# A change to a kernel

A Trainium2 kernel in raw Bass. Each change is traced through the code before it is run; then its result is given, and at the end why.

## The inputs

From the reference program:

~~~python
D_MODEL = 1024
BATCH = 1
SEQ = 256
DEPTH = 2
MEM_LEN = 256
BLK = 128
ROPE_THETA = 10000.0
EPS = 1e-6
NEG_INF = -1e30
A_HEADS = 8
A_KV_HEADS = 2
A_HEAD_DIM = 64
A_WINDOW = 128
B_HEADS = 8
B_Q_RANK = 256
B_KV_RANK = 128
B_NOPE = 64
B_ROPE = 32
B_V = 64
M_HEADS = 4
M_HEAD_DIM = 128
D_FF = 3584
N_EXPERTS = 8
TOP_K = 2
N_BRANCHES = 3
BRANCH_WIDTH = 512
IN_SIZES = (A_HEADS * A_HEAD_DIM,
            A_KV_HEADS * A_HEAD_DIM,
            A_KV_HEADS * A_HEAD_DIM,
            B_Q_RANK,
            B_KV_RANK,
            B_ROPE,
            M_HEADS * M_HEAD_DIM,
            N_BRANCHES * D_MODEL)
IN_WIDTH = 512 + 128 + 128 + 256 + 128 + 32 + 512 + 3 * 1024
kernel_name = "hybrid_gated_swa_mla_mem_moe_encoder"
_drawn_inputs = setup_inputs
def setup_inputs(seed: int = 0) -> dict:
    key = jax.random.key(seed)
    ks = jax.random.split(key, 24)
    n_dense = (DEPTH + 1) // 2
    n_moe = DEPTH // 2
    def w(k, shape, fan_in):
        return jax.random.normal(k, shape, jnp.float32) * (fan_in ** -0.5)
    def gain(k, shape):
        return 1.0 + 0.02 * jax.random.normal(k, shape, jnp.float32)
    x = jax.random.normal(ks[0], (BATCH, SEQ, D_MODEL), jnp.float32)
    mem = jax.random.normal(ks[1], (BATCH, MEM_LEN, D_MODEL), jnp.float32)
    positions = (jax.random.randint(ks[2], (BATCH, 1), 0, SEQ, dtype=jnp.int32)
                 + jnp.arange(SEQ, dtype=jnp.int32)[None, :])
    return {
        "x": x,
        "mem": mem,
        "positions": positions,
        "g_mix": gain(ks[3], (DEPTH, D_MODEL)),
        "w_in": w(ks[4], (DEPTH, D_MODEL, IN_WIDTH), D_MODEL),
        "g_q_lat": gain(ks[5], (DEPTH, B_Q_RANK)),
        "w_uq": w(ks[6], (DEPTH, B_Q_RANK, B_HEADS * (B_NOPE + B_ROPE)), B_Q_RANK),
        "g_kv_lat": gain(ks[7], (DEPTH, B_KV_RANK)),
        "w_ukv": w(ks[8], (DEPTH, B_KV_RANK, B_HEADS * (B_NOPE + B_V)), B_KV_RANK),
        "sink": 0.5 * jax.random.normal(ks[9], (DEPTH, A_HEADS), jnp.float32),
        "w_mem_kv": w(ks[10], (DEPTH, D_MODEL, 2 * M_HEADS * M_HEAD_DIM), D_MODEL),
        "w_branch": w(ks[11], (DEPTH, N_BRANCHES, BRANCH_WIDTH, D_MODEL), BRANCH_WIDTH),
        "w_out": w(ks[12], (DEPTH, D_MODEL, D_MODEL), D_MODEL),
        "g_ffn": gain(ks[13], (DEPTH, D_MODEL)),
        "w_gate_dense": w(ks[14], (n_dense, D_MODEL, D_FF), D_MODEL),
        "w_up_dense": w(ks[15], (n_dense, D_MODEL, D_FF), D_MODEL),
        "w_down_dense": w(ks[16], (n_dense, D_FF, D_MODEL), D_FF),
        "w_router": w(ks[17], (n_moe, D_MODEL, N_EXPERTS), D_MODEL),
        "w_gate_exp": w(ks[18], (n_moe, N_EXPERTS, D_MODEL, D_FF), D_MODEL),
        "w_up_exp": w(ks[19], (n_moe, N_EXPERTS, D_MODEL, D_FF), D_MODEL),
        "w_down_exp": w(ks[20], (n_moe, N_EXPERTS, D_FF, D_MODEL), D_FF),
        "g_mem": gain(ks[21], (D_MODEL,)),
        "g_final": gain(ks[22], (D_MODEL,)),
    }
def setup_inputs(seed=0):
    import zlib
    import numpy as np
    out = dict(_drawn_inputs(seed))
    spreads = {}
    factors = {'g_mix': 8.0,
     'g_q_lat': 8.0,
     'g_kv_lat': 3.746,
     'sink': 8.0,
     'g_mem': 8.0,
     'g_final': 7.991,
     'g_ffn': 3.373}
    for name, (base, spread) in spreads.items():
        noise = np.random.default_rng([zlib.crc32(name.encode()), seed]).standard_normal(out[name].shape)
        drawn = base * np.exp(spread * noise) if base else spread * noise
        out[name] = __import__('jax').numpy.asarray(drawn.astype(out[name].dtype))
    for name, factor in factors.items():
        out[name] = (out[name] * factor).astype(out[name].dtype)
    return out
~~~

## The kernel

This version passes the check below. Parts that the changes do not touch are left out, as marked.

~~~python
import math
from contextlib import ExitStack
import concourse.bass as bass
from concourse import mybir
F32 = mybir.dt.float32
F32R = mybir.dt.float32r
I32 = mybir.dt.int32
U32 = mybir.dt.uint32
ALU = mybir.AluOpType
ACT = mybir.ActivationFunctionType
AX = mybir.AxisListType
P = 128
TOK = 256
NT = TOK // P
D = 1024
KD = D // P
# ... lines 17 to 22 left out
D_FF = 3584
FF_GROUP = 512
GROUPS = D_FF // FF_GROUP
EXPERTS = 8
SLOTS = 128
# ... lines 28 to 38 left out
DEEP = 21
# ... lines 40 to 45 stand in the diff
assert PAIR_CHUNKS % RAW == 0 and PAIR_CHUNKS % SPLIT == 0
# ... lines 47 to 51 left out
class Tally:
    def __init__(self):
        self.count = {}
        self.events = {}
        self.body = None
    def add(self, name, key, n=1):
        self.count[name] = self.count.get(name, 0) + n
        self.events[name, key] = [self.count[name], 0, 1]
        if self.body is not None:
            self.body.append((name, key))
# ... lines 62 to 65 left out
        for name, key in self.body:
# ... lines 67 to 70 left out
    def after(self, name, key, it=0):
        base, per, _ = self.events[name, key]
        return base + it * per
    def last(self, name, key):
        base, per, times = self.events[name, key]
        return base + (times - 1) * per
    def before(self, name, key, it=0):
# ... lines 78 to 80 left out
def mixer_chunks(l):
    return ([("qa", l, c) for c in range(4)] + [("kvcq", l, c) for c in range(4)]
            + [("ckvkr", l, c) for c in range(2)] + [("qm", l, c) for c in range(4)]
            + [("uq", l, c) for c in range(2)] + [("ukv", l, 0)]
# ... lines 85 to 95 stand in the diff
    return [(tag, "D", g, c) for c in range(4)]
def build_tally():
    tl = Tally()
    areas, full_by, free_by, prior, latest = {}, {}, {}, {}, {}
    def psum(key, area, full=None, free=None):
        areas[key] = area
        if full is None:
            full = (f"psum_full{area}", key)
            tl.add(*full)
        if free is None:
            free = (f"psum_free{area}", key)
            tl.add(*free)
        full_by[key], free_by[key] = full, free
        prior[key], latest[area] = latest.get(area), key
    def split(key, area, full=None):
        psum(key, area, full)
        tl.add("hi_copied", key)
    tiles, experts_from = {}, [0]
    def chunks(keys):
        for key in keys:
# ... lines 116 to 139 left out
    for l in range(DEPTH):
# ... lines 141 to 163 left out
        for step in attention_steps():
# ... lines 165 to 213 left out
        else:
# ... lines 215 to 221 left out
            for half in range(2):
                areas["gather", half] = 3
                tl.add("hi_copied", ("gathered", "first", half))
                tl.add("psum_free3", ("gathered", "first", half))
# ... lines 226 to 259 stand in the diff
    return [("A", j) for j in range(4)] + [("B", j) for j in range(4)] + [("M", j) for j in range(2)]
def y_place(u):
    kind, j = attention_units()[u]
    return {"A": (j, 1), "B": (4 + j, 1), "M": (8 + 2 * j, 2)}[kind]
def attention_steps():
    gates = [(g, c) for g in range(6) for c in range(4)]
    n = len(attention_units())
    steps = []
    for u in range(n + 2):
        step = []
# ... lines 270 to 282 left out
def trunk_kernel(nc, A, inv_freq, out):
    tl, areas, full_by, free_by, prior, tiles = build_tally()
    units = attention_units()
    with ExitStack() as ctx:
        def sem(name):
            return ctx.enter_context(nc.semaphore(name))
        def sb_in(scope):
            def tensor(name, shape, dt=F32):
                line = 128 if math.prod(shape[1:]) >= 128 else 16
                return scope.enter_context(nc.sbuf_tensor(name, shape, dt, align_bytes=line))
            return tensor
        sb = sb_in(ctx)
# ... lines 295 to 303 left out
        ident = sb("ident", [P, P])
# ... lines 305 to 315 left out
        power = sb("power", [P, 4])
# ... lines 317 to 329 left out
        sb = sb_in(trunk)
# ... lines 331 to 333 left out
        normed = gates[:, 0:8, :].rearrange("p (t a) n -> p t (a n)", t=NT)
# ... lines 335 to 337 left out
        sb = sb_in(mixer)
# ... lines 339 to 341 left out
        sb = sb_in(attn)
# ... lines 343 to 354 left out
        sb = sb_in(rows)
# ... lines 356 to 360 left out
        sb = sb_in(attn)
# ... lines 362 to 369 left out
        sb = sb_in(mixing)
# ... lines 371 to 376 left out
        sb = sb_in(ffn)
# ... lines 378 to 385 left out
        mem_spill = [nc.dram_tensor(f"mem_spill{i}", (P, KD * TOK), F32, kind="Internal").ap() for i in range(2)]
        mixer.close()
        trunk.close()
        moe = ExitStack()
# ... lines 390 to 396 stand in the diff
        raw += [kM[:, l, :, :].rearrange("p h n -> p (h n)") for l in range(DEPTH)]
        raw += [vM[:, l, :, :].rearrange("p t n -> p (t n)") for l in range(DEPTH)]
        raw += in_gates + in_rows
# ... lines 400 to 412 stand in the diff
        logitsT = sb("logitsT", [EXPERTS, TOK])
        logits = sb("logits", [P, NT, EXPERTS])
# ... lines 415 to 420 left out
        hot = sb("hot", [P, 2, NT, EXPERTS])
# ... lines 422 to 429 stand in the diff
        slot_w = sb("slot_w", [P, 1])
        moe.close()
        ps = [ctx.enter_context(nc.psum_tensor(f"ps{a}", [P, CHUNK], F32)) for a in range(4)]
# ... lines 433 to 437 left out
        psum_full = [sem(f"psum_full{a}") for a in range(4)]
        psum_free = [sem(f"psum_free{a}") for a in range(4)]
        hi_copied = sem("hi_copied")
# ... lines 441 to 449 left out
        routing_constants = sem("routing_constants")
# ... lines 451 to 453 left out
        norm_done = sem("norm_done")
# ... lines 455 to 472 left out
        x_added = sem("x_added")
        silu_done = sem("silu_done")
        act_ready = sem("act_ready")
# ... lines 476 to 486 left out
        turns_ready = sem("turns_ready")
# ... lines 488 to 493 stand in the diff
                    "turns_ready": turns_ready, "x_added": x_added, "hT_split": hT_split}
        for a in range(4):
            counters[f"psum_full{a}"], counters[f"psum_free{a}"] = psum_full[a], psum_free[a]
        def wait_full(eng, key, it=0):
            name, event = full_by[key]
            eng.wait_ge(counters[name], tl.after(name, event, it))
# ... lines 500 to 503 left out
        def wait_free_in_loop(eng, key, it):
            a = areas[key]
            eng.wait_ge(psum_free[a], tl.before(f"psum_free{a}", key, it))
        def wait_read(eng, key, it=0):
            name, event = free_by[key]
            eng.wait_ge(counters[name], tl.after(name, event, it))
        def gathered_by(turn, half, name="psum_full3"):
            per_turn = tl.events[name, ("gathered", "next", half)][1]
            return turn * per_turn + tl.after(name, ("gathered", "first", half))
        def area(key):
            return ps[areas[key]]
        def chunk_no(key, it=0):
            return tl.before("chunk", key, it)
# ... lines 517 to 531 left out
        def chunk_source(key, it=0):
# ... lines 533 to 544 left out
            if kind == "uq":
                _, l, c = key
# ... lines 547 to 549 left out
            if kind == "gate":
                _, l, g, c = key
                n0 = COL_GATES + 512 * g
                return w_in[l, :, 2 * c:2 * c + 2, n0:n0 + 512]
            if kind == "branch":
                _, l, h, i, c = key
                return w_branch[l, i, :, 2 * c:2 * c + 2, 512 * h:512 * h + 512]
            if kind == "out":
                _, l, n, c = key
                return w_out[l, :, 2 * c:2 * c + 2, 512 * n:512 * n + 512]
            _, which, g, c = key
# ... lines 561 to 568 stand in the diff
                if which == "D":
# ... lines 570 to 574 left out
        def chunk_view(key, tile):
            kind = key[0]
            if kind == "ckvkr":
# ... lines 578 to 584 stand in the diff
            return {"ckvkr": 4 * (KV_RANK + B_ROPE), "uq": B_HEADS * B_QK}.get(key[0], CHUNK)
        opening = mem_chunks("memk", 0) + mem_chunks("memv", 0)
        late_k, late_v = mem_chunks("memk", 1), mem_chunks("memv", 1)
# ... lines 588 to 594 stand in the diff
        @block.sync
        def _(sp):
            def load(key, it=0, weights_of=None):
# ... lines 598 to 600 left out
                src = chunk_source(key, it if weights_of is None else weights_of)
                sp.dma_start(chunk_view(key, raw[tile(key)]), src).then_inc(chunk_loaded[tile(key)], 16)
            for t in range(NT):
                sp.dma_start(normed[:, t, :], A["mem"][0, P * t:P * (t + 1)]).then_inc(mem_loaded[t], 16)
# ... lines 605 to 650 left out
        def _(pool):
# ... lines 652 to 676 left out
            nc.gpsimd.affine_select(out=mask[:, 0, P:], in_=mask[:, 0, P:], compare_op=ALU.is_ge, fill=MASKED,
                                    base=0, pattern=[[-1, P]], channel_multiplier=1).then_inc(constants, 1)
            nc.gpsimd.affine_select(out=mask[:, 1, 0:P], in_=mask[:, 1, 0:P], compare_op=ALU.is_ge, fill=MASKED,
                                    base=0, pattern=[[1, P]], channel_multiplier=-1).then_inc(constants, 1)
            load_gain(1, A["g_mix"][0])
            for l in range(DEPTH):
                rstd_of(2 * l + 1)
                load_gain(2 * l + 2, A["g_ffn"][l])
                pool.wait_ge(chunk_used, tl.after("chunk", ("qa", l, 3)))
# ... lines 686 to 693 left out
                    nc.gpsimd.memset(zeros[:, :].bitcast(F32), 0.0).then_inc(zeros_ready, 1)
# ... lines 695 to 701 stand in the diff
                                   allow_small_or_imprecise_dtypes=True).then_inc(routing_constants, 1)
# ... lines 703 to 708 stand in the diff
            s = nc.scalar
            def hi_of(key, it=0):
                n = slot(key)
                w = chunk_width(key)
                loads, loads_per_turn, _ = tl.events[f"loaded{tile(key)}", key]
                eng.wait_ge(chunk_loaded[tile(key)], 16 * loads + it * (16 * loads_per_turn))
                if not isinstance(it, int) or n >= SPLIT:
                    eng.wait_ge(chunk_used, chunk_no(key, it) - SPLIT + 1)
                s.activation(whi[n % SPLIT][:, 0:w], raw[tile(key)][:, 0:w], ACT.Copy).then_inc(chunk_hi, 1)
            def copy_hi(key, dst, src, it=0):
                wait_full(eng, key, it)
                s.activation(dst, src, ACT.Copy).then_inc(hi_copied, 1)
# ... lines 721 to 922 left out
            s.activation(normed_hi[:, :, :], normed, ACT.Copy).then_inc(normed_hi_ready, 1)
            copy_out(("router",), logitsT[:, :], ps[2][0:EXPERTS, 0:TOK])
            eng.wait_ge(diff_ready, 1)
            s.activation(pair_e[:, :], pair_d[:, :], ACT.Exp).then_inc(ratio_ready, 1)
            eng.wait_ge(turns_ready, 1)
            turns = s.value_load(turns_i[0:1, 0:1], min_val=EXPERTS, max_val=2 * EXPERTS)
            def gathered_hi(turn):
                for half in range(2):
                    eng.wait_ge(psum_full[3], gathered_by(turn, half))
                    s.activation(xg_hi[:, 4 * half:4 * (half + 1), :].rearrange("p k n -> p (k n)"),
                                 ps[3][:, 512 * half:512 * (half + 1)], ACT.Copy).then_inc(hi_copied, 1)
            def turn_starts(turn):
                for key in moe_loop[0:AHEAD]:
                    hi_of(key, turn)
            s.activation(silu_m[:, 0:1], meansq[:, 0:1], ACT.Silu)
            turn_starts(0)
            gathered_hi(0)
            with s.Fori(0, turns) as e:
                done_m = [AHEAD]
                def upto(n):
                    for key in moe_loop[done_m[0]:n]:
# ... lines 944 to 972 stand in the diff
                cols = slice(512 * half, 512 * (half + 1))
                s.activation(y_out_hi[:, cols], ps[2][:, cols], ACT.Copy, scale=slot_w[:, 0:1]).then_inc(y_copied, 1)
            for t in range(NT):
                eng.wait_ge(x_added, tl.after("x_added", ("scatter", t), turns))
# ... lines 977 to 979 left out
        def _(eng):
            v = nc.vector
            steps = [0]
            def step(ins):
                steps[0] += 1
                ins.then_inc(dve_step, 1)
                eng.wait_ge(dve_step, steps[0])
# ... lines 987 to 992 left out
            def rest(key, lo, src, hi, it=0):
                eng.wait_ge(hi_copied, tl.after("hi_copied", key, it))
                v.tensor_tensor(lo, src, hi.bitcast(F32), ALU.subtract).then_inc(psum_free[areas[key]], 1)
# ... lines 996 to 1079 left out
            for l in range(DEPTH):
# ... lines 1081 to 1256 left out
                if l == 0:
# ... lines 1258 to 1291 left out
                    def add_down(t, half):
                        wait_full(eng, ("down", t, half))
                        cols = slice(512 * half, 512 * (half + 1))
                        v.tensor_tensor(x[:, t, cols], ps[2 + t][:, cols], x[:, t, cols], ALU.add).then_inc(x_added, 1)
# ... lines 1296 to 1301 left out
                        add_down(1, half)
# ... lines 1303 to 1309 stand in the diff
            step(v.max(top8[:, 1, :], logits[:, 1, :]))
# ... lines 1311 to 1318 left out
            v.tensor_tensor(routed[:, :, :], hot[:, 0, :, :], hot[:, 1, :, :], ALU.add).then_inc(masks_ready, 1)
# ... lines 1320 to 1330 left out
            step(v.tensor_tensor(both, both, routed[:, :, :].rearrange("p t e -> p (t e)"), ALU.mult))
            for turn in range(2):
# ... lines 1333 to 1339 stand in the diff
                ins = v.tensor_scalar(onehot_next[:, t, :], iotaS[:, :], cur_next[:, t:t + 1], None, ALU.is_equal)
            ins.then_inc(routed_sem, 1)
            step(v.tensor_scalar(turns_f[:, :], most[:, :], SLOTS + 0.5, float(EXPERTS), ALU.is_gt, ALU.mult))
            step(v.tensor_scalar(turns_f[:, :], turns_f[:, :], float(EXPERTS), None, ALU.add))
            v.tensor_copy(turns_i[:, :], turns_f[:, :]).then_inc(turns_ready, 1)
            for t in range(NT):
                v.tensor_copy(back[:, P * t:P * (t + 1)], ones[:, :])
            eng.wait_ge(turns_ready, 1)
            turns = v.value_load(turns_i[0:1, 0:1], min_val=EXPERTS, max_val=2 * EXPERTS)
            def slots_of(e):
                v.tensor_copy(cur_next[:, :], route[:, bass.ds(e, 1), :].rearrange("p a b -> p (a b)")).then_inc(picked, 1)
                eng.wait_ge(picked, e)
                for t in range(NT):
                    ins = v.tensor_scalar(onehot_next[:, t, :], iotaS[:, :], cur_next[:, t:t + 1], None, ALU.is_equal)
                ins.then_inc(routed_sem, 1)
            def gathered_lo(turn):
                for half in range(2):
                    part = slice(4 * half, 4 * (half + 1))
                    eng.wait_ge(hi_copied, gathered_by(turn, half, "hi_copied"))
                    v.tensor_tensor(xg_lo[:, part, :].rearrange("p k n -> p (k n)"), ps[3][:, 512 * half:512 * (half + 1)],
                                    xg_hi[:, part, :].rearrange("p k n -> p (k n)").bitcast(F32),
                                    ALU.subtract).then_inc(psum_free[3], 1)
            def y_rest(cols):
                v.scalar_tensor_tensor(y_out_lo[:, cols], ps[2][:, cols], slot_w[:, 0:1], y_out_hi[:, cols].bitcast(F32),
                                       ALU.mult, ALU.subtract).then_inc(y_split, 1)
            def add_scattered(e):
                for t in range(NT):
                    key = ("scatter", t)
                    wait_full(eng, key, e)
                    v.tensor_tensor(x[:, t, :], area(key)[:, :], x[:, t, :], ALU.add).then_inc(x_added, 1)
# ... lines 1370 to 1377 stand in the diff
                    for key in moe_loop[done_m[0]:n]:
                        lo_of(key, e)
                    done_m[0] = max(done_m[0], n)
                def moe_product(g):
# ... lines 1382 to 1411 stand in the diff
                y_rest(slice(512 * half, 512 * (half + 1)))
            add_scattered(turns)
            norm(5, x, x)
        @block.tensor
        def _(pe):
            mm = nc.tensor.matmul
            def three(o, w_hi, w_lo, a_hi, a_lo, start, stop, stationary):
                for i, (w, a) in enumerate(((w_hi, a_hi), (w_hi, a_lo), (w_lo, a_hi))):
                    lhsT, rhs = (w, a) if stationary else (a, w)
                    ins = mm(o, lhsT, rhs, start=start and i == 0, stop=stop and i == 2, skip_group_check=True)
                return ins
            def wait_chunk(key, it=0):
                pe.wait_ge(chunk_split, chunk_no(key, it) + 1)
                n = slot(key) % SPLIT
                return whi[n], wlo[n]
# ... lines 1427 to 1434 left out
            def moving_chunk(key, a_hi, a_lo, outs, blocks, width, first, last, it=0):
                hi, lo = wait_chunk(key, it)
                for kk in range(blocks):
                    w = slice(width * kk, width * (kk + 1))
                    for t, o in enumerate(outs):
                        ins = three(o, hi[:, w], lo[:, w], a_hi(kk, t), a_lo(kk, t),
                                    first and kk == 0, last and kk == blocks - 1, False)
                return ins
            def used(ins):
                ins.then_inc(chunk_used, 1)
# ... lines 1445 to 1741 left out
            def gather():
                for k in range(KD):
                    for t in range(NT):
                        for i, part in enumerate((normed_hi, normed_lo)):
                            ins = mm(ps[3][:, SLOTS * k:SLOTS * (k + 1)], part[:, t, P * k:P * (k + 1)],
                                     onehot_next[:, t, :], start=t == 0 and i == 0, stop=t == NT - 1 and i == 1)
                    if k % (KD // 2) == KD // 2 - 1:
                        ins.then_inc(psum_full[3], 1)
            def scatter(e, in_halves=False):
                pe.wait_ge(y_split, e + 1)
                for t in range(NT):
                    for half in range(2):
                        if in_halves and t == 0 and half == 1:
                            pe.wait_ge(y_split, e + 2)
                        w = slice(512 * half, 512 * (half + 1))
                        for i, part in enumerate((y_out_hi, y_out_lo)):
                            ins = mm(area(("scatter", t))[:, w], back[:, P * t:P * (t + 1)], part[:, w], start=i == 0, stop=i == 1)
                    ins.then_inc(psum_full[areas["scatter", t]], 1)
            keep_busy(8)
# ... lines 1761 to 1766 stand in the diff
            with nc.tensor.Fori(0, turns) as e:
                pe.wait_ge(psum_free[3], gathered_by(e, 0, "psum_free3"))
                def transposed_act(g):
# ... lines 1770 to 1817 stand in the diff
          "w_up_exp", "w_down_exp", "g_mem", "g_final"]
# ... lines 1819 to 1837 left out
~~~

## The check

Each version is built for the chip and then run in the instruction-level simulator with its race detector on. The run must end, and the outputs must be finite and agree with the reference within bounds. A version can fail by a data race, a semaphore race, a deadlock, NaN or inf, wrong values, a read of memory that it has not written, or a refusal by the build. The simulator fills memory that was never written with NaN and refuses most reads of bytes that still belong to an earlier tile. The race detector takes semaphore waits and drains, with what follows from them, as order. Queue order serves between TensorE's matmuls and transposes, except in the row-tile case below; on another engine it does not order a compute instruction's write after an earlier compute instruction's read, whatever the distance. It also counts as data races, when nothing orders them, two engines on one PSUM bank and 32-partition quadrant, reads included; two matmuls from different row tiles of one tiling mode into one bank and quadrant; and two Pool instructions in which different Q7 cores both read or both write the same 16 partitions, the cores being counted from each operand's start partition. A wait on an engine's compute instruction covers its earlier compute instructions. Most reads of SBUF or PSUM bytes last written under another tensor's name are refused, padding included.

## Change 1, to the kernel above

~~~diff
--- before.py
+++ after.py
@@ -40,6 +40,8 @@
 LATE = 3
 SPLIT = 4
 AHEAD = 2
+WIDE = 3
+ROWS_SPLIT = 4
 FFN_CHUNKS = 3 * GROUPS * 4
 PAIR_CHUNKS = 24
 assert FFN_CHUNKS % DEEP == 0 and FFN_CHUNKS % SPLIT == 0
@@ -85,11 +87,6 @@
             + [("gate", l, g, c) for g in range(6) for c in range(4)]
             + [("branch", l, h, i, c) for h in range(2) for i in range(BRANCHES) for c in range(2)]
             + [("out", l, n, c) for part in range(2) for n in range(2) for c in (2 * part, 2 * part + 1)])
-def group_order():
-    steps = [("GU", 0)]
-    for g in range(1, GROUPS):
-        steps += [("GU", g), ("D", g - 1)]
-    return steps + [("D", GROUPS - 1)]
 def group_chunks(tag, kind, g):
     if kind == "GU":
         return [(tag, "G", g, c) for c in range(4)] + [(tag, "U", g, c) for c in range(4)]
@@ -226,34 +223,39 @@
             experts_from[0] = tl.count["chunk"]
             tl.enter_loop()
             tl.add("routed", "onehot_next")
-            for kind, g in group_order():
-                last_chunk = chunks(group_chunks("moe", kind, g))
-                if kind == "GU":
-                    tl.add("silu_done", ("moe", g))
-                    tl.add("act_ready", ("moe", g))
-                    psum(("moe", "GU", g), 0, last_chunk, ("act_ready", ("moe", g)))
-                    if g == 0:
-                        for t in range(NT):
-                            tl.add("x_added", ("scatter", t))
-                            psum(("scatter", t), (3, 2)[t], free=("x_added", ("scatter", t)))
-                        split(("moe", "T", 0), 1)
-                elif g + 1 < GROUPS:
-                    split(("moe", "T", g + 1), 1)
-            for half in range(2):
-                tl.add("psum_full3", ("gathered", "next", half))
-                tl.add("hi_copied", ("gathered", "next", half))
-                tl.add("psum_free3", ("gathered", "next", half))
+            for which, s in expert_order():
+                last_chunk = chunks(expert_chunks(which, s))
+                if which == "G":
+                    tl.add("silu_done", ("moe", s))
+                    psum(("moe", "G", s), 0, last_chunk, ("silu_done", ("moe", s)))
+                elif which == "U":
+                    tl.add("act_ready", ("moe", s))
+                    psum(("moe", "U", s), 1, last_chunk, ("act_ready", ("moe", s)))
+                if (which, s) == ("G", 0):
+                    for t in range(NT):
+                        tl.add("x_added", ("scatter", t))
+                        psum(("scatter", t), (3, 2)[t], free=("x_added", ("scatter", t)))
+                if (which, s) == ("U", WIDE):
+                    for half in range(2):
+                        tl.add("psum_full3", ("gathered", "next", half))
+                        tl.add("hi_copied", ("gathered", "next", half))
+                        tl.add("psum_free3", ("gathered", "next", half))
+                done = {("G", 1): 0, ("D", 0): 1, ("D", 1): 2, ("D", 2): 3}
+                if (which, s) in done:
+                    split(("moe", "T", done[which, s]), 3)
             tl.leave_loop(EXPERTS)
     return tl, areas, full_by, free_by, prior, tiles
 def dense_pair():
     return [("pair", "GU", 1), ("pair", "D", 0), ("pair", "GU", 2), ("pair", "D", 1)]
-def before_silu(g):
-    return order_index("GU", g) + 8 + SPLIT - 1
-def before_split(g):
-    return order_index("GU", 0) + 8 + SPLIT if g == 0 else order_index("D", g - 1) + 4 + SPLIT - 1
-def order_index(kind, g):
-    steps = group_order()
-    return sum(8 if k == "GU" else 4 for k, _ in steps[:steps.index((kind, g))])
+def expert_order():
+    return [("G", 0), ("U", 0), ("G", 1), ("U", 1), ("D", 0), ("G", 2), ("U", 2), ("D", 1),
+            ("G", 3), ("U", 3), ("D", 2), ("D", 3)]
+def expert_chunks(which, s):
+    return [("moe", which, s, c) for c in range(8 if s < WIDE else 4)]
+def through(which, s, c=None):
+    steps = expert_order()
+    n = sum(len(expert_chunks(*step)) for step in steps[:steps.index((which, s))])
+    return n + (len(expert_chunks(which, s)) if c is None else c + 1) + SPLIT - 1
 def gate_order():
     return [2 * i + h for h in range(2) for i in range(BRANCHES)]
 def attention_units():
@@ -390,7 +392,8 @@
         sb = sb_in(moe)
         in_rows = [sb(f"raw{i}", [P, CHUNK]) for i in range(DEEP - LATE, DEEP)]
         y_out_hi = sb("y_out_hi", [P, D], F32R)
-        normed_lo = sb("normed_lo", [P, NT, D], F32R)
+        held = sb("held", [P, NT, D])
+        x_rows = held[:, 0, :]
         normed_hi = sb("normed_hi", [P, NT, D], F32R)
         in_gates = [sb(f"raw{i}", [P, CHUNK]) for i in range(DEEP - LATE - 2, DEEP - LATE)]
         raw += [sb(f"raw{i}", [P, CHUNK]) for i in range(RAW, RAW + 6)]
@@ -400,13 +403,18 @@
         assert len(raw) == DEEP
         xg_hi = sb("xg_hi", [P, KD, SLOTS], F32R)
         xg_lo = sb("xg_lo", [P, KD, SLOTS], F32R)
-        actm_hi = [sb(f"actm_hi{i}", [P, 4, SLOTS], F32R) for i in range(2)]
-        actm_lo = [sb(f"actm_lo{i}", [P, 4, SLOTS], F32R) for i in range(2)]
+        gathering = ExitStack()
+        normed_lo = sb_in(gathering)("normed_lo", [P, NT, D], F32R)
+        gathering.close()
+        actm_hi = [sb(f"actm_hi{i}", [P, j, SLOTS], F32R) for i, j in enumerate((8, 4))]
+        actm_lo = [sb(f"actm_lo{i}", [P, j, SLOTS], F32R) for i, j in enumerate((8, 4))]
+        normed_rows = nc.dram_tensor("normed_rows", (TOK, D), F32, kind="Internal").ap()
         y_out_lo = sb("y_out_lo", [P, D], F32R)
         back = sb("back", [P, TOK], F32R)
+        back_next = sb("back_next", [P, TOK], F32R)
         onehot_next = sb("onehot_next", [P, NT, SLOTS], F32R)
-        silu_m = sb("silu_m", [P, FF_GROUP])
-        act_m = sb("act_m", [P, FF_GROUP])
+        silu_m = sb("silu_m", [P, 2 * FF_GROUP])
+        act_m = sb("act_m", [P, 2 * FF_GROUP])
         earlier = sb("earlier", [P, P])
         ones = sb("ones", [P, P])
         iotaS = sb("iotaS", [P, SLOTS])
@@ -422,8 +430,12 @@
         routed = sb("routed", [P, NT, EXPERTS])
         route_w = sb("route_w", [P, NT, EXPERTS])
         iota8 = sb("iota8", [P, EXPERTS])
-        route = sb("route", [P, 2 * EXPERTS + 1, 4])
-        cur_next = sb("cur_next", [P, 4])
+        route = sb("route", [P, 2 * EXPERTS + 1, 8])
+        cur_next = sb("cur_next", [P, 8])
+        token = sb("token", [P, NT])
+        row_index = sb("row_index", [P, 1], U32)
+        pool_scratch = sb("pool_scratch", [P, 1])
+        slot_w_next = sb("slot_w_next", [P, 1])
         most = sb("most", [P, 1])
         turns_f = sb("turns_f", [P, 1])
         turns_i = sb("turns_i", [P, 1], I32)
@@ -488,6 +500,10 @@
         picked = sem("picked")
         routed_sem = sem("routed")
         back_full = sem("back_full")
+        back_copied = sem("back_copied")
+        row_index_ready = sem("row_index_ready")
+        rows_stored = sem("rows_stored")
+        rows_in = sem("rows_in")
         stored = sem("stored")
         counters = {"chunk": chunk_used, "qa_ready": qa_ready, "k_ready": k_ready, "qb_copied": qb_copied,
                     "exp_done": exp_done, "silu_done": silu_done, "act_ready": act_ready,
@@ -561,8 +577,10 @@
             if kind == "moe":
                 w = expert_w[which][it]
                 if which == "D":
-                    return w[4 * g + c]
-                return w[:, 2 * c:2 * c + 2, FF_GROUP * g:FF_GROUP * (g + 1)]
+                    return w[8 * g + c]
+                if g < WIDE:
+                    return w[:, c, 2 * FF_GROUP * g:2 * FF_GROUP * (g + 1)]
+                return w[:, 2 * c:2 * c + 2, 2 * FF_GROUP * g:]
             w = dense_w[which][0]
             if kind == "dense":
                 g = GROUPS - 1 if g == "last" else g
@@ -578,7 +596,7 @@
                 return tile[:, 0:4 * (KV_RANK + B_ROPE)].rearrange("p (k n) -> p k n", k=4)
             if kind == "uq":
                 return tile[:, 0:B_HEADS * B_QK]
-            if kind == "ukv" or key[1] == "D":
+            if kind == "ukv" or key[1] == "D" or kind == "moe" and key[2] < WIDE:
                 return tile[:, :]
             return tile[:, :].rearrange("p (k n) -> p k n", k=2)
         def chunk_width(key):
@@ -588,7 +606,7 @@
         dense_first = group_chunks("dense", "GU", 0)
         dense_loop = [c for tag, kind, g in dense_pair() for c in group_chunks(tag, kind, g)]
         dense_last = group_chunks("dense", "D", "last")
-        moe_loop = [c for kind, g in group_order() for c in group_chunks("moe", kind, g)]
+        moe_loop = [c for which, s in expert_order() for c in expert_chunks(which, s)]
         DENSE_TURNS = (GROUPS - 1) // 2
         assert len(dense_loop) == PAIR_CHUNKS and len(moe_loop) == FFN_CHUNKS
         block = ctx.enter_context(nc.Block())
@@ -695,7 +713,9 @@
                 else:
                     nc.gpsimd.memset(ones[:, :], 1.0).then_inc(routing_constants, 1)
                     nc.gpsimd.memset(slot_w[:, :], 0.0).then_inc(routing_constants, 1)
-                    nc.gpsimd.memset(route[:, 2 * EXPERTS, :], -1.0).then_inc(routing_constants, 1)
+                    nc.gpsimd.memset(route[:, :, :], -1.0).then_inc(routing_constants, 1)
+                    nc.gpsimd.iota(token[:, :], pattern=[[P, NT]], base=0, channel_multiplier=1,
+                                   allow_small_or_imprecise_dtypes=True).then_inc(routing_constants, 1)
                     nc.gpsimd.iota(iota8[:, :], pattern=[[1, EXPERTS]], base=0, channel_multiplier=0,
                                    allow_small_or_imprecise_dtypes=True).then_inc(routing_constants, 1)
                     nc.gpsimd.iota(iotaS[:, :], pattern=[[1, SLOTS]], base=0, channel_multiplier=0,
@@ -703,6 +723,16 @@
                     pool.wait_ge(routing_constants, 1)
                     nc.gpsimd.affine_select(out=earlier[:, :], in_=ones[:, :], compare_op=ALU.is_gt, fill=0.0, base=0,
                                             pattern=[[1, P]], channel_multiplier=-1).then_inc(routing_constants, 1)
+            pool.wait_ge(norm_done, NT * 5)
+            pool.dma_start(normed_rows.rearrange("(t p) d -> p t d", p=P), normed).then_inc(rows_stored, 16)
+            pool.wait_ge(rows_stored, 16)
+            pool.wait_ge(turns_ready, 1)
+            turns = nc.gpsimd.value_load(turns_i[0:1, 0:1], min_val=EXPERTS, max_val=2 * EXPERTS)
+            with nc.gpsimd.Fori(0, turns) as e:
+                pool.wait_ge(row_index_ready, e + 1)
+                nc.gpsimd.tensor_tensor(pool_scratch[:, :], power[:, 0:1], power[:, 1:2], ALU.add)
+                nc.gpsimd.indirect_dma_start(x_rows, None, normed_rows,
+                                             bass.IndirectOffsetOnAxis(ap=row_index[:, 0:1], axis=0)).then_inc(rows_in, 16)
             rstd_of(5)
         @block.scalar
         def _(eng):
@@ -944,29 +974,38 @@
                         hi_of(key, e)
                     done_m[0] = max(done_m[0], n)
                 def moe_silu(g):
-                    wait_full(eng, ("moe", "GU", g), e)
+                    wait_full(eng, ("moe", "G", g), e)
                     if g:
                         eng.wait_ge(act_ready, tl.after("act_ready", ("moe", g - 1), e))
-                    s.activation(silu_m[:, :], ps[0][:, 0:FF_GROUP], ACT.Silu).then_inc(silu_done, 1)
+                    n = len(expert_chunks("D", g)) * P
+                    s.activation(silu_m[:, 0:n], ps[0][:, 0:n], ACT.Silu).then_inc(silu_done, 1)
                 def moe_hi(g):
                     key = ("moe", "T", g)
                     wait_full(eng, key, e)
-                    s.activation(actm_hi[g % 2][:, :, :], ps[1][:, 0:FF_GROUP].rearrange("p (a n) -> p a n", a=4),
+                    j = len(expert_chunks("D", g))
+                    s.activation(actm_hi[g // WIDE][:, :, :], ps[3][:, 0:P * j].rearrange("p (a n) -> p a n", a=j),
                                  ACT.Copy).then_inc(hi_copied, 1)
                 upto(4)
                 eng.wait_ge(chunk_used, chunk_no(moe_loop[0], e))
                 s.activation(y_out_hi[:, :], ps[2][:, :], ACT.Copy, scale=slot_w[:, 0:1]).then_inc(y_copied, 1)
-                upto(before_silu(0))
+                upto(through("G", 0))
                 moe_silu(0)
-                upto(before_split(0))
+                upto(through("G", 1))
+                moe_silu(1)
                 moe_hi(0)
-                for g in range(1, GROUPS):
-                    upto(before_silu(g))
-                    moe_silu(g)
-                    upto(before_split(g))
-                    moe_hi(g)
+                upto(through("D", 0))
+                moe_hi(1)
+                upto(through("G", 2))
+                moe_silu(2)
+                upto(through("D", 1))
+                moe_hi(2)
+                upto(through("G", 3))
+                moe_silu(3)
+                upto(through("U", 3))
+                gathered_hi(e + 1)
+                upto(through("D", 2, ROWS_SPLIT))
+                moe_hi(3)
                 upto(FFN_CHUNKS)
-                gathered_hi(e + 1)
                 turn_starts(e + 1)
             eng.wait_ge(chunk_used, chunk_no(moe_loop[0], turns))
             for half in range(2):
@@ -1303,7 +1342,7 @@
             eng.wait_ge(normed_hi_ready, 1)
             v.tensor_tensor(normed_lo[:, :, :], normed, normed_hi[:, :, :].bitcast(F32), ALU.subtract).then_inc(normed_split, 1)
             wait_full(eng, ("router_T",))
-            eng.wait_ge(routing_constants, 6)
+            eng.wait_ge(routing_constants, 7)
             v.tensor_copy(logits[:, :, :], ps[2][:, 0:NT * EXPERTS].rearrange("p (t n) -> p t n", t=NT)).then_inc(psum_free[2], 1)
             wait_read(eng, ("router_T",))
             v.max(top8[:, 0, :], logits[:, 0, :])
@@ -1333,7 +1372,8 @@
                 part = route[:, EXPERTS * turn:EXPERTS * (turn + 1), :]
                 v.tensor_scalar(part[:, :, 0:NT], logits[:, :, :].rearrange("p t e -> p e t"), float(1 + SLOTS * turn),
                                 None, ALU.subtract)
-                step(v.tensor_copy(part[:, :, 2:2 + NT], route_w[:, :, :].rearrange("p t e -> p e t")))
+                v.tensor_copy(part[:, :, 3:3 + 2 * NT:2], token[:, :].unsqueeze(1).to_broadcast([P, EXPERTS, NT]))
+                step(v.tensor_copy(part[:, :, 2:2 + 2 * NT:2], route_w[:, :, :].rearrange("p t e -> p e t")))
             step(v.tensor_reduce(most[:, :], ps[3][:, NT * EXPERTS:(NT + 1) * EXPERTS], AX.X, ALU.max))
             step(v.tensor_copy(cur_next[:, :], route[:, 0, :]))
             for t in range(NT):
@@ -1370,8 +1410,13 @@
             def turn_starts(turn):
                 for key in moe_loop[0:AHEAD]:
                     lo_of(key, turn)
+            def slots_out(src):
+                v.tensor_copy(slot_w_next[:, :], src[:, TOK:TOK + 1])
+                v.tensor_copy(back_next[:, :], src[:, 0:TOK]).then_inc(back_copied, 1)
             turn_starts(0)
             gathered_lo(0)
+            eng.wait_ge(back_full, 1)
+            slots_out(ps[1])
             with v.Fori(0, turns) as e:
                 done_m = [AHEAD]
                 def upto(n):
@@ -1382,30 +1427,42 @@
                     eng.wait_ge(silu_done, tl.after("silu_done", ("moe", g), e))
                     if g:
                         wait_full(eng, ("moe", "T", g - 1), e)
-                    v.tensor_tensor(act_m[:, :], ps[0][:, FF_GROUP:], silu_m[:, :], ALU.mult).then_inc(act_ready, 1)
+                    wait_full(eng, ("moe", "U", g), e)
+                    n = len(expert_chunks("D", g)) * P
+                    v.tensor_tensor(act_m[:, 0:n], ps[1][:, 0:n], silu_m[:, 0:n], ALU.mult).then_inc(act_ready, 1)
                 def moe_rest(g):
-                    rest(("moe", "T", g), actm_lo[g % 2][:, :, :],
-                         ps[1][:, 0:FF_GROUP].rearrange("p (a n) -> p a n", a=4), actm_hi[g % 2][:, :, :], e)
+                    j = len(expert_chunks("D", g))
+                    rest(("moe", "T", g), actm_lo[g // WIDE][:, :, :],
+                         ps[3][:, 0:P * j].rearrange("p (a n) -> p a n", a=j), actm_hi[g // WIDE][:, :, :], e)
                 upto(4)
                 eng.wait_ge(y_copied, e + 1)
                 y_rest(slice(0, D))
-                upto(before_silu(0))
+                slots_of(e + 1)
+                upto(through("G", 0))
+                add_scattered(e)
+                v.tensor_copy(slot_w[:, :], slot_w_next[:, :])
+                v.tensor_copy(back[:, :], back_next[:, :].bitcast(F32))
+                upto(through("U", 0))
                 moe_product(0)
-                upto(before_split(0))
+                eng.wait_ge(back_full, e + 2)
+                v.tensor_copy(row_index[:, :], ps[3][:, TOK + 1:TOK + 2]).then_inc(row_index_ready, 1)
+                slots_out(ps[3])
+                upto(through("G", 1))
                 moe_rest(0)
-                add_scattered(e)
-                eng.wait_ge(back_full, e + 1)
-                v.tensor_copy(slot_w[:, :], ps[1][:, FF_GROUP + TOK:FF_GROUP + TOK + 1])
-                v.tensor_copy(back[:, :], ps[1][:, FF_GROUP:FF_GROUP + TOK])
-                upto(before_split(0) + 4)
-                slots_of(e + 1)
-                for g in range(1, GROUPS):
-                    upto(before_silu(g))
-                    moe_product(g)
-                    upto(before_split(g))
-                    moe_rest(g)
+                upto(through("U", 1))
+                moe_product(1)
+                upto(through("D", 0))
+                moe_rest(1)
+                upto(through("U", 2))
+                moe_product(2)
+                upto(through("D", 1))
+                moe_rest(2)
+                upto(through("U", 3))
+                moe_product(3)
+                gathered_lo(e + 1)
+                upto(through("D", 2, ROWS_SPLIT))
+                moe_rest(3)
                 upto(FFN_CHUNKS)
-                gathered_lo(e + 1)
                 turn_starts(e + 1)
             for half in range(2):
                 eng.wait_ge(y_copied, turns + (half + 1))
@@ -1761,6 +1818,14 @@
             pe.wait_ge(normed_split, 1)
             pe.wait_ge(routed_sem, 1)
             gather()
+            def slots_back(dst):
+                slots = onehot_next[:, :, :].bitcast(F32)
+                for t in range(NT):
+                    mm(dst[:, TOK:TOK + 2], slots[:, t, :], cur_next[:, 2 + 2 * t:4 + 2 * t], start=t == 0, stop=t == NT - 1)
+                for t in range(NT):
+                    ins = nc.tensor.transpose(dst[:, P * t:P * (t + 1)], slots[:, t, :], ident[:, :])
+                ins.then_inc(back_full, 1)
+            slots_back(ps[1])
             keep_busy(4)
             pe.wait_ge(turns_ready, 1)
             turns = nc.tensor.value_load(turns_i[0:1, 0:1], min_val=EXPERTS, max_val=2 * EXPERTS)
@@ -1770,48 +1835,64 @@
                     key = ("moe", "T", g)
                     pe.wait_ge(act_ready, tl.after("act_ready", ("moe", g), e))
                     wait_free_in_loop(pe, key, e)
-                    for j in range(4):
-                        ins = nc.tensor.transpose(ps[1][:, P * j:P * (j + 1)], act_m[:, P * j:P * (j + 1)], ident[:, :])
-                    ins.then_inc(psum_full[1], 1)
-                for kind, g in group_order():
-                    if kind == "GU":
-                        if g:
-                            pe.wait_ge(act_ready, tl.after("act_ready", ("moe", g - 1), e))
-                        for which in "GU":
-                            o = ps[0][:, 0:FF_GROUP] if which == "G" else ps[0][:, FF_GROUP:]
-                            for c in range(4):
-                                if which == "G" and g == 0 and c == 2:
-                                    pe.wait_ge(psum_free[3], gathered_by(e, 1, "psum_free3"))
-                                ins = moving_chunk(("moe", which, g, c), lambda kk, t: xg_hi[:, 2 * c + kk, :],
-                                                   lambda kk, t: xg_lo[:, 2 * c + kk, :], [o], 2, 512, c == 0, c == 3, e)
-                                used(ins)
-                        if g == 0:
-                            scatter(e)
-                            slots = onehot_next[:, :, :].bitcast(F32)
-                            for t in range(NT):
-                                mm(ps[1][:, FF_GROUP + TOK:FF_GROUP + TOK + 1], slots[:, t, :], cur_next[:, 2 + t:3 + t],
-                                   start=t == 0, stop=t == NT - 1)
-                            for t in range(NT):
-                                ins = nc.tensor.transpose(ps[1][:, FF_GROUP + P * t:FF_GROUP + P * (t + 1)], slots[:, t, :],
-                                                          ident[:, :])
-                            ins.then_inc(back_full, 1)
-                            transposed_act(0)
-                    else:
+                    for j in range(len(expert_chunks("D", g))):
+                        ins = nc.tensor.transpose(ps[3][:, P * j:P * (j + 1)], act_m[:, P * j:P * (j + 1)], ident[:, :])
+                    ins.then_inc(psum_full[3], 1)
+                def transposed_rows():
+                    pe.wait_ge(rows_in, e * 16 + 16)
+                    pe.wait_ge(psum_free[3], tl.after("psum_free3", ("moe", "T", 2), e))
+                    for k in range(KD):
+                        ins = nc.tensor.transpose(ps[3][:, SLOTS * k:SLOTS * (k + 1)], x_rows[:, P * k:P * (k + 1)], ident[:, :])
+                        if k % (KD // 2) == KD // 2 - 1:
+                            ins.then_inc(psum_full[3], 1)
+                def up_chunk(which, g, c):
+                    key, acc = ("moe", which, g, c), ps["GU".index(which)]
+                    if g == WIDE:
+                        return moving_chunk(key, lambda kk, t: xg_hi[:, 2 * c + kk, :], lambda kk, t: xg_lo[:, 2 * c + kk, :],
+                                            [acc[:, 0:FF_GROUP]], 2, 512, c == 0, c == 3, e)
+                    hi, lo = wait_chunk(key, e)
+                    for half in range(2):
+                        w = slice(512 * half, 512 * (half + 1))
+                        ins = three(acc[:, w], hi[:, w], lo[:, w], xg_hi[:, c, :], xg_lo[:, c, :], c == 0, c == KD - 1, False)
+                    return ins
+                def down_chunk(g, c):
+                    hi, lo = wait_chunk(("moe", "D", g, c), e)
+                    for half in range(2):
+                        w = slice(512 * half, 512 * (half + 1))
+                        ins = three(ps[2][:, w], hi[:, w], lo[:, w], actm_hi[g // WIDE][:, c, :], actm_lo[g // WIDE][:, c, :],
+                                    g == 0 and c == 0, g == WIDE and c == 3, False)
+                    return ins
+                for which, g in expert_order():
+                    if (which, g) == ("U", 0):
+                        pe.wait_ge(back_copied, e + 1)
+                    if (which, g) == ("G", 1):
+                        pe.wait_ge(silu_done, tl.after("silu_done", ("moe", 0), e))
+                    if which == "D":
                         wait_read(pe, ("moe", "T", g), e)
                         if g == 0:
                             pe.wait_ge(x_added, tl.after("x_added", ("scatter", 1), e))
-                        for j in range(4):
-                            hi, lo = wait_chunk(("moe", "D", g, j), e)
-                            for half in range(2):
-                                w = slice(512 * half, 512 * (half + 1))
-                                ins = three(ps[2][:, w], hi[:, w], lo[:, w], actm_hi[g % 2][:, j, :],
-                                            actm_lo[g % 2][:, j, :], g == 0 and j == 0, g == GROUPS - 1 and j == 3, False)
-                            used(ins)
-                        if g + 1 < GROUPS:
-                            transposed_act(g + 1)
-                        if g + 2 == GROUPS:
-                            pe.wait_ge(routed_sem, tl.after("routed", "onehot_next", e))
-                            gather()
+                    for c in range(len(expert_chunks(which, g))):
+                        if which == "D":
+                            used(down_chunk(g, c))
+                            if g == 2 and c == ROWS_SPLIT:
+                                transposed_act(3)
+                        else:
+                            if (which, g) == ("G", 0) and c == KD // 2:
+                                pe.wait_ge(psum_free[3], gathered_by(e, 1, "psum_free3"))
+                            used(up_chunk(which, g, c))
+                    if (which, g) == ("G", 0):
+                        scatter(e)
+                    if (which, g) == ("U", 0):
+                        pe.wait_ge(x_added, tl.after("x_added", ("scatter", 0), e))
+                        pe.wait_ge(routed_sem, tl.after("routed", "onehot_next", e))
+                        slots_back(ps[3])
+                    if (which, g) == ("G", 1):
+                        pe.wait_ge(back_copied, e + 2)
+                        transposed_act(0)
+                    if which == "D" and g < 2:
+                        transposed_act(g + 1)
+                    if (which, g) == ("U", WIDE):
+                        transposed_rows()
             scatter(turns, in_halves=True)
 INPUTS = ["x", "mem", "positions", "g_mix", "w_in", "g_q_lat", "w_uq", "g_kv_lat", "w_ukv", "sink", "w_mem_kv",
           "w_branch", "w_out", "g_ffn", "w_gate_dense", "w_up_dense", "w_down_dense", "w_router", "w_gate_exp",
~~~

### Trace

1. Hunks, in order.
- Constants WIDE=3 and ROWS_SPLIT=4 are added, and `group_order` goes.
- The tally now follows `expert_order`. G goes to ps[0], U to ps[1] and T0..T3 to ps[3]. The "gathered next" events are placed at ("U", 3), and T3 at ("D", 2).
- `through` replaces `before_silu` and `before_split`.
- In SBUF, `held`/`x_rows` are new and `normed_lo` now aliases the actm tiles. `actm`, `silu_m` and `act_m` are wider. `back_next`, `slot_w_next`, `token`, `row_index`, `pool_scratch` and DRAM `normed_rows` are new, and `route` gets 8 columns.
- Four semaphores are new: back_copied, row_index_ready, rows_stored, rows_in.
- Chunk sources and views change to 1024-wide rows.
- Pool gets a full `route` memset, the `token` iota, a store of `normed`, and a loop of indirect gathers.
- Scalar, Vector and Tensor get a new turn order. The per-turn gather by matmul becomes `transposed_rows`.

2. Chunks. G and U have 8+8+8+4=28 each, and so has D, so one turn has 84 = 3*7*4 chunks. G3 reads columns 3072:3584 in four chunks of two K blocks. D reads `w[8 * g + c]`, rows 0..27. The assertion on FFN_CHUNKS holds.

3. Routing columns. `part[:, :, 2:6:2]` puts weights at 2 and 4, and `3:7:2` puts tokens at 3 and 5. `slots_back` takes `cur_next[:, 2 + 2 * t:4 + 2 * t]`, which is one weight and one token per t. Columns 6 and 7 come from the memset of the whole route. The constants are ones, slot_w, route, token, iota8, iotaS and earlier: seven increments, as `wait_ge(routing_constants, 7)` asks. An empty slot gets token 0 and weight 0, so its index stays in bounds.

4. Is ps[0] or ps[1] overwritten too early? G1 waits silu_done(0). U1 follows `transposed_act(0)`, which waits act_ready 0. G2 and U2 follow T1 (act_ready 1), and G3 and U3 follow T2 (act_ready 2). The next G0 follows T3 (act_ready 3). U0 waits `back_copied, e + 1`, so in turn 0 the copy out of ps[1] is finished. These banks are guarded inside the loop. `keep_busy(4)` stands between `slots_back(ps[1])` and the loop, but its target is in lines left out.

5. Can `back_next` be rewritten before its copy into `back` has read it? The copy comes before `upto(through("U", 0))`, which splits chunks 11..18. PE needs the split of chunk 15 before U0 is full, and `moe_product(0)` waits for that. `slots_out(ps[3])` comes later still. Closed. For `slot_w` and `back`, `add_scattered(e)` waits on the scatter, which waits on y_split, so the old reads are over.

6. Is `cur_next` overwritten by `slots_of(e + 1)` while PE reads it? In turn 0, Vector has waited `back_full, 1` before the loop. In turn e it waited e+1 during turn e-1. Closed by these waits.

7. `normed_lo` takes 8192 bytes and the actm tiles 4096+2048+4096+2048=12288, so the alias stays inside them. Their first write follows T0, which PE issues after the gather's matmuls. The Trainium skill states that matmuls start and complete in program order. Closed for actm. Who overwrites `normed` while Pool's store reads it depends on the layout and on the SP loads left out.

8. Counts on ps[3]. `gathered_by` is unchanged: `turn * per_turn + tl.after(name, ("gathered", "first", half))`. It gives the right count for a "next" event only if that event's base equals first + per_turn. Before the change the psum_free3 body held only the two gathered events, since T was in ps[1], and the scatter was freed through x_added. The hi_copied body had T0..T6 and then two gathered events: nine. Let F be the count before the loop, so that first half 0 is F-1. Next half 0 was then F+8 = (F-1)+9, which agrees.

9. The same sum now. The hi_copied body is T0, T1, T2, g0, g1, T3, because U3 precedes D2 in `expert_order`. per_turn is 6. In turn 0 the real counts are g0=F+4, g1=F+5, T3=F+6. `gathered_by(1, 0, "hi_copied")` gives F-1+6=F+5, and half 1 gives F+6. Each is one too high. The second names the copy of T3.

10. psum_full3 has a body of scatter 0, T0, T1, T2, g0, g1, T3: seven. The lines that add its "first" halves are left out. If they are the last events before the loop, `gathered_by(1, 1)` likewise asks for T3's increment. The Vector side needs no such assumption: the two adds of hi_copied and psum_free3 for "first" are printed just before `tl.enter_loop()`.

11. Do the high counts only delay the engines, or close a cycle? Turn 0, Vector: `gathered_lo(e + 1)` half 1 waits hi_copied >= F+6. The sixth copy of the turn is `moe_hi(3)`, after `gathered_hi(e + 1)` on Scalar. `moe_hi(3)` runs `wait_full` on T3.

12. T3 is filled by `transposed_act(3)` on PE at D2, c=4. It first runs `wait_free_in_loop`: psum_free3 must reach the count before T3. The psum_free3 body is also T0, T1, T2, g0, g1, T3, so with F' free events before the loop the target is F'+5. Vector has given T0, T1, T2 and, after half 0, g0: F'+4. The fifth is the half 1 subtraction, which is behind the wait of step 11.

13. So Vector waits for Scalar's T3 copy, Scalar waits for PE's T3 transposes, and PE waits for Vector's half 1 free. No other instruction increments hi_copied or psum_free[3] in that stretch. The chunk copies use chunk_hi, and `slots_out` uses back_copied. If step 10's assumption holds, Scalar already stops in `gathered_hi`, and the loop closes the same way.

14. Could `leave_loop` repair the count? Its body is left out, but `after` is `base + it * per`. `wait_full` and `wait_free_in_loop` need T3 after g1 in that same order. The old formula fitted only a gather at the end of the body.

15. Remaining places. `x_rows` is written by the indirect DMA and PE waits `rows_in, e * 16 + 16`. The next write follows row_index_ready of the next turn, which comes after later PE work. `row_index` is rewritten only after rows_in was consumed. All these are ordered.

16. Weighing. The store of `normed` against later loads, and `keep_busy`, are possible earlier races that rest on unseen lines. The cycle of steps 11 to 13 is met in turn 0 on every schedule. The forecast is that the run stops in the first expert turn with Vector, Scalar and PE waiting on each other.

Verdict before the run: it deadlocks (chance of passing: 4 in 100).

### Result

The version deadlocked.

~~~text
DeadlockException: Deadlock detected!
simulate(): machine quiescent with 20 timeline(s) still parked — deadlock:
  Core 0: PE waits for DVE, DVE waits for ACT, ACT waits for PE.
  The program has branches, so an instruction said to be still to come may never run.
  Core 0: PE is stuck at I-10443 (Matmult, kernel.py:1478): chunk_spl
~~~

## Why change 1 failed

Another version passed the same check. Against the failing version (the hunks that bear on the fault; 5 others are left out):

~~~diff
--- before.py
+++ after.py
@@ -523,9 +524,13 @@
         def wait_read(eng, key, it=0):
             name, event = free_by[key]
             eng.wait_ge(counters[name], tl.after(name, event, it))
-        def gathered_by(turn, half, name="psum_full3"):
-            per_turn = tl.events[name, ("gathered", "next", half)][1]
-            return turn * per_turn + tl.after(name, ("gathered", "first", half))
+        def gathered_by(half, name, it=None):
+            if it is None:
+                return tl.after(name, ("gathered", "first", half))
+            return tl.after(name, ("gathered", "next", half), it)
+        def gathered_free(turn, half):
+            per_turn = tl.events["psum_free3", ("gathered", "next", half)][1]
+            return turn * per_turn + tl.after("psum_free3", ("gathered", "first", half))
         def area(key):
             return ps[areas[key]]
         def chunk_no(key, it=0):
@@ -956,9 +962,9 @@
             s.activation(pair_e[:, :], pair_d[:, :], ACT.Exp).then_inc(ratio_ready, 1)
             eng.wait_ge(turns_ready, 1)
             turns = s.value_load(turns_i[0:1, 0:1], min_val=EXPERTS, max_val=2 * EXPERTS)
-            def gathered_hi(turn):
+            def gathered_hi(it=None):
                 for half in range(2):
-                    eng.wait_ge(psum_full[3], gathered_by(turn, half))
+                    eng.wait_ge(psum_full[3], gathered_by(half, "psum_full3", it))
                     s.activation(xg_hi[:, 4 * half:4 * (half + 1), :].rearrange("p k n -> p (k n)"),
                                  ps[3][:, 512 * half:512 * (half + 1)], ACT.Copy).then_inc(hi_copied, 1)
             def turn_starts(turn):
@@ -1002,7 +1008,7 @@
                 upto(through("G", 3))
                 moe_silu(3)
                 upto(through("U", 3))
-                gathered_hi(e + 1)
+                gathered_hi(e)
                 upto(through("D", 2, ROWS_SPLIT))
                 moe_hi(3)
                 upto(FFN_CHUNKS)
@@ -1392,10 +1398,10 @@
                 for t in range(NT):
                     ins = v.tensor_scalar(onehot_next[:, t, :], iotaS[:, :], cur_next[:, t:t + 1], None, ALU.is_equal)
                 ins.then_inc(routed_sem, 1)
-            def gathered_lo(turn):
+            def gathered_lo(it=None):
                 for half in range(2):
                     part = slice(4 * half, 4 * (half + 1))
-                    eng.wait_ge(hi_copied, gathered_by(turn, half, "hi_copied"))
+                    eng.wait_ge(hi_copied, gathered_by(half, "hi_copied", it))
                     v.tensor_tensor(xg_lo[:, part, :].rearrange("p k n -> p (k n)"), ps[3][:, 512 * half:512 * (half + 1)],
                                     xg_hi[:, part, :].rearrange("p k n -> p (k n)").bitcast(F32),
                                     ALU.subtract).then_inc(psum_free[3], 1)
@@ -1459,7 +1466,7 @@
                 moe_rest(2)
                 upto(through("U", 3))
                 moe_product(3)
-                gathered_lo(e + 1)
+                gathered_lo(e)
                 upto(through("D", 2, ROWS_SPLIT))
                 moe_rest(3)
                 upto(FFN_CHUNKS)
@@ -1830,7 +1837,7 @@
             pe.wait_ge(turns_ready, 1)
             turns = nc.tensor.value_load(turns_i[0:1, 0:1], min_val=EXPERTS, max_val=2 * EXPERTS)
             with nc.tensor.Fori(0, turns) as e:
-                pe.wait_ge(psum_free[3], gathered_by(e, 0, "psum_free3"))
+                pe.wait_ge(psum_free[3], gathered_free(e, 0))
                 def transposed_act(g):
                     key = ("moe", "T", g)
                     pe.wait_ge(act_ready, tl.after("act_ready", ("moe", g), e))
@@ -1878,7 +1885,7 @@
                                 transposed_act(3)
                         else:
                             if (which, g) == ("G", 0) and c == KD // 2:
-                                pe.wait_ge(psum_free[3], gathered_by(e, 1, "psum_free3"))
+                                pe.wait_ge(psum_free[3], gathered_free(e, 1))
                             used(up_chunk(which, g, c))
                     if (which, g) == ("G", 0):
                         scatter(e)
~~~

The scalar and vector engines wait in a turn for counts one too high. `gathered_by` returns `turn * per_turn + tl.after(name, ("gathered", "first", half))`, which fits only if the gathered events end the loop body. The change puts T3 after them.

With F the hi_copied count before the loop, turn 0 gives g0=F+4, g1=F+5, T3=F+6, but the formula asks F+5 and F+6. On psum_full3 the same happens if the first gather's events are last before the loop: ACT's half 1 then asks for T3's increment and likely parks, so DVE likely parks at half 0. DVE has by then split 72+3=75 chunks, so PE stops at D2 c=3, waiting on chunk_split, before `transposed_act(3)` at c=4. That matches the message: PE waits for DVE, DVE for ACT, ACT for PE.

The repair's `tl.after(name, ("gathered", "next", half), it)`, called with `e`, names the real events, so it is a cure. `gathered_free` keeps the old sum, but PE uses it at the next turn's start, when T3 has been freed. The deciding rule, that a wait needs its increments, is in the code. The Trainium skill's hang page lists unsatisfiable semaphore waits as a cause of hangs, so a chip would hang too (not run).

The trace in hindsight. The forecast was right. Steps 8 and 9 decided it: the wait names the event after the intended one. Step 13 is false in "PE waits for Vector's half 1 free": PE stops earlier, on chunk_split at D2 c=3, since `through("U", 3)` gives 75 chunks and that is the 76th. Step 12's "after half 0, g0: F'+4" is also wrong for Vector: half 0 asks F+5, g1's copy, which ACT makes only after its own half 1 wait; if ACT parks there, the count stays F'+3. Steps 10 and 13 rested on left-out lines for psum_full3. Step 15's `row_index` order holds by its waits; the passing version adds `index_seen` as well, and no run isolates it. The store of `normed` and `keep_busy` drew no report before the stop.

To carry over. When events in a counted loop body are reordered, recompute every wait formula that reaches a later event as an earlier one plus a whole turn. It holds only while as many increments of that semaphore follow the event in the body as follow the earlier one before the loop.
